# A change to a kernel

A Trainium2 kernel in Tile. Each change is traced through the code before it is run; then its result is given, and at the end why.

## The inputs

From the reference program:

~~~python
D_MODEL = 1024
BATCH = 1
SEQ = 512
DEPTH = 1
CHUNK = 64
Q_BLOCK = 128
EPS = 1e-6
D_FF = 2816
N_MOD = 9
GDN_HEADS = 4
GDN_DK = 128
GDN_DV = 128
CONV_K = 4
MLA_HEADS = 4
MLA_NOPE = 128
MLA_ROPE = 64
MLA_V = 128
MLA_Q_LORA = 384
MLA_KV_LORA = 256
ROPE_BASE = 10000.0
GDN_WIDTH = GDN_HEADS * GDN_DV
MLA_WIDTH = MLA_HEADS * MLA_V
MIX_WIDTH = GDN_WIDTH + MLA_WIDTH
IN_SPLITS = (GDN_HEADS * GDN_DK,
             GDN_HEADS * GDN_DK,
             GDN_WIDTH,
             GDN_WIDTH,
             GDN_HEADS,
             GDN_HEADS,
             MLA_Q_LORA,
             MLA_KV_LORA,
             MLA_ROPE)
N_IN = sum(IN_SPLITS)
IN_OFFSETS = tuple(int(o) for o in np.cumsum(IN_SPLITS)[:-1])
kernel_name = "hybrid_gdn_mla_macaron_adaln_block"
~~~

The reference program's inputs, by name, type and shape:

~~~text
x: float32 [1, 512, 1024]
c: float32 [1, 1024]
positions: int32 [1, 512]
w_ada: float32 [1, 1024, 9216]
b_ada: float32 [1, 9216]
ffn1_w_in: float32 [1, 1024, 5632]
ffn1_w_out: float32 [1, 2816, 1024]
w_in: float32 [1, 1024, 2760]
gdn_conv_w: float32 [1, 4, 1536]
gdn_a_log: float32 [1, 4]
gdn_dt_bias: float32 [1, 4]
gdn_norm_w: float32 [1, 128]
mla_q_norm_w: float32 [1, 384]
mla_w_uq: float32 [1, 384, 768]
mla_kv_norm_w: float32 [1, 256]
mla_w_ukv: float32 [1, 256, 1024]
qkn_q_nope: float32 [1, 128]
qkn_q_rope: float32 [1, 64]
qkn_k_nope: float32 [1, 128]
qkn_k_rope: float32 [1, 64]
mla_out_norm_w: float32 [1, 128]
w_out: float32 [1, 1024, 1024]
ffn2_w_in: float32 [1, 1024, 5632]
ffn2_w_out: float32 [1, 2816, 1024]
~~~

## The kernel

This version passes the check below. Parts that the changes do not touch are left out, as marked.

~~~python
import math
from contextlib import contextmanager
import numpy as np
import concourse.bass as bass
import concourse.tile as tile
from concourse import mybir
from concourse.masks import make_identity
from concourse._compat import with_exitstack
F32 = mybir.dt.float32
F32R = mybir.dt.float32r
I32 = mybir.dt.int32
AF = mybir.ActivationFunctionType
# ... lines 13 to 26 left out
def drain(*gens):
    gens = list(gens)
    while gens:
# ... lines 30 to 32 left out
class Side:
    def __init__(self, wide=1):
        self.todo, self.open, self.wide, self.at = [], [], wide, 0
    def add(self, *gens):
        self.todo.extend(gens)
    def step(self, n=1):
        for _ in range(n):
            while len(self.open) < self.wide and self.todo:
                self.open.append(self.todo.pop(0))
            if not self.open:
                return
            self.at %= len(self.open)
            if next(self.open[self.at], "end") == "end":
                self.open.pop(self.at)
            else:
                self.at += 1
    def flush(self):
        while self.open or self.todo:
            self.step()
class Rates:
    def __init__(self, sides, rates):
        self.sides, self.rates, self.at = sides, rates, 0
    def step(self, n=1):
        self.at += n
        for side, r in zip(self.sides, self.rates):
            side.step(int(self.at * r + .01) - int((self.at - n) * r + .01))
class Block:
# ... lines 60 to 90 left out
    def traced(self):
# ... lines 92 to 94 left out
        found += every[next(k for k in reversed(range(len(every))) if every[k] is last) + 1:]
# ... lines 96 to 108 left out
    def matmuls_in_order(self, after=None):
        self.loose = set()
        with self.traced() as block:
            yield
        for i in block:
            if i.engine == mybir.EngineType.PE and i.name not in self.loose:
                if after:
                    self.follow(i, after)
                after = i.name
        self.last_mm = after
# ... lines 119 to 131 left out
    def rsqrt(self, v, n, y=None, t=None):
        nc = self.nc
        y = self.small(n, "ry", bufs=6) if y is None else y
# ... lines 135 to 137 left out
        t = self.small(n, "rt") if t is None else t
# ... lines 139 to 199 left out
    def prefetch(self, n):
        while len(self.ready) < n and self.specs:
# ... lines 202 to 514 left out
    def ffn1(self):
# ... lines 516 to 525 left out
        def units(f0, f1):
            for f in range(f0, f1):
                ps = []
                for _ in range(2):
# ... lines 530 to 532 left out
                    side.step()
                    ps.append(p)
                side.step(1)
                consts.step()
# ... lines 537 to 545 left out
    def down(self, act, gate, norm):
# ... lines 547 to 566 left out
        for t in range(last):
            if t == 1:
                self.masks()
            for i, _ in enumerate(parts(t, full)):
                side.step((2, 1, 2)[i])
# ... lines 572 to 712 left out
    def ffn2_rest(self, ps):
# ... lines 714 to 722 left out
        tasks, fill = {}, {}
# ... lines 724 to 734 left out
        def down(k0, m, start, rate):
# ... lines 736 to 763 left out
            for t in range(KT):
                for k in range(m):
                    fill.setdefault(at(t * m + k), []).append(lambda t=t, k=k: k_step(t, k))
# ... lines 767 to 845 left out
        for s in range(0, stop + 13):
# ... lines 847 to 850 left out
            for go in fill.pop(s, []):
# ... lines 852 to 854 left out
        assert not fill
# ... lines 856 to 951 left out
    def masks(self):
# ... lines 953 to 958 left out
        g.affine_select(out=self.emask, in_=self.emask, pattern=[[1, P]], compare_op=ALU.is_ge, fill=-200.0, base=0,
                        channel_multiplier=-1)
        self.triu = next(room)
        g.affine_select(out=self.triu, in_=self.ones, pattern=[[1, P]], compare_op=ALU.is_ge, fill=0.0, base=0,
# ... lines 963 to 965 left out
        g.affine_select(out=dv, in_=self.ones.rearrange("p (j i) -> p j i", i=16), pattern=[[-16, 8], [0, 16]],
                        compare_op=ALU.is_ge, fill=0.0, base=0, channel_multiplier=1)
        g.affine_select(out=dv, in_=dv, pattern=[[16, 8], [0, 16]], compare_op=ALU.is_ge, fill=0.0, base=15,
# ... lines 969 to 971 left out
        g.affine_select(out=mv, in_=self.ones.rearrange("p (j i) -> p j i", i=16), pattern=[[-16, 8], [0, 16]],
                        compare_op=ALU.is_ge, fill=0.0, base=-16, channel_multiplier=1)
        g.affine_select(out=mv, in_=mv, pattern=[[16, 8], [0, 16]], compare_op=ALU.is_ge, fill=0.0, base=31,
# ... lines 975 to 981 left out
    def sincos(self, ang):
        nc, v = self.nc, self.nc.vector
        two_pi = 2.0 * math.pi
        cs, rest = [], two_pi
        for bits in (9, 20, 32, 44):
            c = math.floor(rest * 2.0 ** bits) / 2.0 ** bits
            cs.append(c)
            rest -= c
# ... lines 990 to 1034 left out
    def dense_units(self, n, side, steps, finish, tied=False):
        if tied:
            self.prefetch(2)
        for i in range(n):
            u, p = self.ready.pop(0) if tied else self.next_unit(), self.acc()
            for k in range(0, 8, 2):
                self.dense(p, u, self.h, k0=k, k1=k + 2)
                side.step(steps)
# ... lines 1043 to 1049 left out
    def latents(self, nb):
# ... lines 1051 to 1056 left out
        def gather(ps):
            parts, acc = [], None
            for p in ps:
# ... lines 1060 to 1062 left out
                if acc is None:
# ... lines 1064 to 1231 left out
    def squares(self, ft, keep=None):
        nc = self.nc
        ss = self.const([P, 16], s="l2")
        for p in range(NB):
# ... lines 1236 to 1238 left out
            if keep is not None:
# ... lines 1240 to 1325 left out
    def inverse(self, p):
# ... lines 1327 to 1339 left out
        py = self.aux()
# ... lines 1341 to 1352 left out
        py, y = self.aux(), self.slot(s="Y")
# ... lines 1354 to 1380 left out
        py, y = self.aux(), self.slot(s="Y")
# ... lines 1382 to 1393 left out
        self.inv[p] = un
    def solve(self, p, vT):
# ... lines 1396 to 1399 left out
        u = self.inv[p]
# ... lines 1401 to 1407 left out
            self.kd[p] = self.slot(s="kd")
            self.mul(h4(self.kd[p]), h4(kt), self.bc(self.kcd[:, c4], 4), nc.gpsimd)
        yield
        pu = self.aux()
        for h in range(4):
            nc.tensor.matmul(pu[:, hs(h)], u[:, hs(h)], vb[:, hs(h)], start=True, stop=True)
        self.us[p] = self.slot(s="uu")
        nc.scalar.copy(self.us[p], pu)
        yield
        if p == 0:
            self.wk[p] = True
            return
        pw = self.aux()
        for h in range(4):
            nc.tensor.matmul(pw[:, hs(h)], kbg[:, hs(h)], u[:, hs(h)], start=True, stop=True)
        self.wk[p] = self.slot(s="w")
        nc.scalar.copy(self.wk[p], pw)
    def recur(self, p):
        nc = self.nc
        h4 = lambda x: x.rearrange("p (h d) -> p h d", h=4)
        hs = lambda h: slice(h * P, (h + 1) * P)
        S, last = self.S, p == NB - 1
        ts = slice(p * P, (p + 1) * P)
        o = self.slot(s="o")
        if S is None:
            vn = self.us[p]
        else:
            pw = self.aux()
            for h in range(4):
                nc.tensor.matmul(pw[:, hs(h)], self.wk[p][:, hs(h)], S[:, hs(h)], start=True, stop=True)
            vn = self.slot(s="vn")
            nc.vector.tensor_tensor(out=vn, in0=self.us[p], in1=pw, op=ALU.subtract)
            if not last:
                sg = self.slot(s="Sg")
                self.mul(h4(sg), h4(S), self.bc(self.gl[:, 4 * p:4 * p + 4], 4), nc.gpsimd)
            pq = self.aux()
            for h in range(4):
                nc.tensor.matmul(pq[:, hs(h)], self.qT[h][:, ts], S[:, hs(h)], start=True, stop=True)
            for h in range(4):
                nc.scalar.activation(o[:, hs(h)], pq[:, hs(h)], AF.Copy, scale=self.eG[:, 4 * p + h:4 * p + h + 1])
        yield
        if not last:
            pst = self.aux()
            for h in range(4):
                nc.tensor.matmul(pst[:, hs(h)], self.kd[p][:, hs(h)], vn[:, hs(h)], start=True, stop=True)
            self.S = self.slot(s="S")
            if S is None:
                nc.vector.tensor_copy(self.S, pst)
            else:
                nc.vector.tensor_tensor(out=self.S, in0=sg, in1=pst, op=ALU.add)
        po = self.aux()
        for h in range(4):
            nc.tensor.matmul(po[:, hs(h)], self.qk[p][:, hs(h)], vn[:, hs(h)], start=True, stop=True)
        if S is None:
            nc.scalar.copy(o, po)
        else:
            nc.vector.tensor_tensor(out=o, in0=o, in1=po, op=ALU.add)
        self.o[p] = o
        yield
    def gated_out(self, p):
        nc = self.nc
        ss = self.small(4, "gs")
        self.head_squares(self.o[p], ss)
        ve = self.small(4, "ve")
        nc.vector.scalar_tensor_tensor(out=ve, in0=ss, scalar=1.0 / P, in1=self.oe[:, 4 * p:4 * p + 4], op0=ALU.mult,
                                       op1=ALU.add)
        r = self.rsqrt(ve, 4)
        yield
        on = self.head_scale(self.o[p], r)
        yield
        j = self.vcol["gdn_norm_w"]
        pt = self.aux()
        for h in range(4):
            nc.tensor.transpose(pt[:, h * P:(h + 1) * P], on[:, h * P:(h + 1) * P], self.ident)
        m = self.slot(s="mf")
        ts = slice(p * P, (p + 1) * P)
        for h in range(4):
            hs = slice(h * P, (h + 1) * P)
            mh, ml = self.mixed[h]
            nc.vector.scalar_tensor_tensor(out=m[:, hs], in0=pt[:, hs], scalar=self.cwT[:, j:j + 1],
# ... lines 1488 to 1493 stand in the diff
        self.nc.scalar.activation(sq, o, AF.Square)
        self.nc.vector.tensor_reduce(out=ss, in_=sq.rearrange("p (h d) -> p h d", h=4), axis=AX.X, op=ALU.add)
    def head_scale(self, o, r):
        on = self.slot(s="on")
        h4 = lambda x: x.rearrange("p (h d) -> p h d", h=4)
        self.mul(h4(on), h4(o), self.bc(r, 4))
        return on
    def head_tiles(self, tiles, gain):
        pt = self.aux()
        for b in range(NB):
            self.nc.tensor.transpose(pt[:, b * P:(b + 1) * P], tiles[b], self.ident)
        t = self.slot(s="nT")
        self.nc.scalar.activation(t, pt, AF.Copy, scale=gain)
        return t
    def prep_q(self, q):
        nc = self.nc
        room = self.slot(s="sq3")
        s3, ve = room[:, :48], room[:, 48:80]
        for b in range(NB):
            for g in range(2):
                c = 6 * (2 * b + g)
                s = self.slot(s="aqq")
                nc.scalar.activation(s[:, :384], q[b][g][:, :384], AF.Square)
                nc.vector.tensor_reduce(out=s3[:, c:c + 6], in_=s[:, :384].rearrange("p (e d) -> p e d", e=6), axis=AX.X,
                                        op=ALU.add)
            if b % 2:
                yield
        s3 = s3.rearrange("p (q e) -> p q e", e=3)
        nc.vector.tensor_tensor(out=ve[:, :16], in0=s3[:, :, 0], in1=s3[:, :, 1], op=ALU.add)
        nc.vector.tensor_scalar(out=ve[:, :16], in0=ve[:, :16], scalar1=1.0 / 128, scalar2=EPS, op0=ALU.mult, op1=ALU.add)
        nc.vector.tensor_scalar(out=ve[:, 16:], in0=s3[:, :, 2], scalar1=1.0 / 64, scalar2=EPS, op0=ALU.mult, op1=ALU.add)
        r = self.rsqrt(ve, 32, room[:, 80:112], room[:, 112:144])
        rqn, rqr = r[:, :16], r[:, 16:]
        qr = []
        for b in range(0, NB, 2):
            x = self.slot(s="qrx").rearrange("p (b h c) -> p b h c", b=2, h=4)
            for e in range(2):
                for g in range(2):
                    qv = q[b + e][g][:, :384].rearrange("p (h d) -> p h d", h=2)[:, :, 128:]
                    c = 4 * (b + e) + 2 * g
                    self.mul(x[:, e, 2 * g:2 * g + 2, :], qv, self.bc(rqr[:, c:c + 2], 2, 64))
            o = self.slot(s="qro")
            tb = lambda t: t[:, b:b + 2, :].unsqueeze(2).to_broadcast([P, 2, 4, 64])
            self.rope(o.rearrange("p (b h c) -> p b h c", b=2, h=4), x, tb(self.rope_c["q"]), tb(self.rope_s["q"]))
            qr += [o[:, :256], o[:, 256:]]
            yield
        for g in range(2):
            pt = self.aux()
            for b in range(NB):
                nc.tensor.transpose(pt[:, b * P:(b + 1) * P], qr[b][:, g * P:(g + 1) * P], self.ident)
            t = self.slot(s="qrT")
            nc.scalar.copy(t, pt)
            self.qrT.append(t)
        for b in range(NB):
            for g in range(2):
                for e in range(2):
                    qv, c = q[b][g][:, 192 * e:192 * e + P], 4 * b + 2 * g + e
                    nc.scalar.activation(qv, qv, AF.Copy, scale=rqn[:, c:c + 1])
        yield
        for h in range(4):
            c = (h % 2) * 192
            self.qnT.append(self.head_tiles([q[b][h // 2][:, c:c + P] for b in range(NB)], self.gqn))
            yield
    def prep_k(self, kn):
        nc = self.nc
        sk_n = self.const([P, 16], s="skn")
        kr = self.kab[:, :288].rearrange("p (b c) -> p b c", b=NB)[:, :, :64]
        s = self.slot(s="krq")
        sv = s[:, :256].rearrange("p (b c) -> p b c", b=NB)
        nc.scalar.activation(sv, kr, AF.Square)
        ss = self.small(4, "krs")
        nc.vector.tensor_reduce(out=ss, in_=sv, axis=AX.X, op=ALU.add)
        rr = self.rms_cols(ss, 4, 64)
        kx = self.slot(s="krx")
        xv = kx[:, :256].rearrange("p (b c) -> p b c", b=NB)
        self.mul(xv, kr, self.bc(rr, 4, 64))
        ko = self.slot(s="kro")
        ov = ko.rearrange("p (b e c) -> p b e c", b=NB, e=2)
        self.rope(ov[:, :, 0, :], xv, self.rope_c["k"], self.rope_s["k"])
        nc.vector.tensor_copy(ov[:, :, 1, :], ov[:, :, 0, :])
# ... lines 1574 to 1605 left out
    def attend(self, i, g, v):
# ... lines 1607 to 1611 left out
        for p, h in zip(ps, heads):
            if self.ao[h] is None:
                self.ao[h] = self.slot(s="ao")
                self.al[h] = self.const([P, NB], s="al")
            nc.tensor.matmul(p[:, :n], self.qnT[h][:, ts], self.knT[h][:, :n], start=True, stop=False)
        for e, p in enumerate(ps):
            rp = slice(64 * e, 64 * e + 64)
            nc.tensor.matmul(p[:, :n], self.qrT[g][rp, ts], self.krT[rp, :n], start=False, stop=True,
                             tile_position=(64 * e, 0))
        pr = []
        for p, h in zip(ps, heads):
            nc.vector.memset(p[0:64, n - 64:n], -1.0e30)
            m = self.small(1, "mx")
            nc.vector.tensor_reduce(out=m, in_=p[:, :n], axis=AX.X, op=ALU.max, negate=True)
            pr.append(self.slot(s="pr"))
            self.table(pr[-1][:, :n], p[:, :n], AF.Exp, bias=m, accum_out=self.al[h][:, i:i + 1])
        yield
        both = 2 * n <= NT
        pT = []
        for e in range(2):
            if e == 0 or not both:
                pt = self.aux()
            at = e * n if both else 0
            for b in range(i + 1):
                nc.tensor.transpose(pt[:, at + b * P:at + (b + 1) * P], pr[e][:, b * P:(b + 1) * P], self.ident)
            if both and e == 0:
                continue
            t = self.slot(s="pT")
            nc.scalar.copy(t[:, :at + n], pt[:, :at + n])
            pT += [t[:, :n], t[:, n:]] if both else [t]
            yield
        po = self.aux()
        for e, h in enumerate(heads):
            for b in range(i + 1):
                nc.tensor.matmul(po[:, e * P:(e + 1) * P], pT[e][:, b * P:(b + 1) * P], v[b][:, h * P:(h + 1) * P],
                                 start=(b == 0), stop=(b == i))
            nc.scalar.copy(self.ao[h][:, ts], po[:, e * P:(e + 1) * P])
            yield
        self.left[g] -= 1
        if self.left[g] == 0:
            for h in heads:
                yield from self.attended(h)
                yield
    def attended(self, h):
        nc = self.nc
        ss, ve = self.small(4, "as"), self.small(4, "ve")
        nc.vector.scalar_tensor_tensor(out=ve, in0=self.al[h], scalar=EPS, in1=self.al[h], op0=ALU.mult, op1=ALU.mult)
        self.head_squares(self.ao[h], ss)
        nc.vector.scalar_tensor_tensor(out=ve, in0=ss, scalar=1.0 / P, in1=ve, op0=ALU.mult, op1=ALU.add)
        r = self.rsqrt(ve, 4)
        yield
        on = self.head_scale(self.ao[h], r)
        pt = self.aux()
        for i in range(NB):
            nc.tensor.transpose(pt[:, i * P:(i + 1) * P], on[:, i * P:(i + 1) * P], self.ident)
        yield
        j = self.vcol["mla_out_norm_w"]
        gain = self.cwT[:, j:j + 1]
        mh, ml = self.mixed[4 + h] = self.slot(F32R, "mh"), self.slot(F32R, "ml")
        nc.scalar.activation(mh, pt, AF.Copy, scale=gain)
        nc.vector.scalar_tensor_tensor(out=ml, in0=pt, scalar=gain, in1=mh.bitcast(F32), op0=ALU.mult, op1=ALU.subtract)
    def mixer(self, nb):
        nc, tc = self.nc, self.tc
        lat = self.latents(nb)
        self.dp = self.ctx.enter_context(tc.tile_pool(name="dp", bufs=1, space=bass.MemoryType.DRAM))
        sides = chain, deltas, att = Side(), Side(), Side()
        self.q = self.kv = None
        chain.add(self.lifts(*lat))
        self.ao, self.al, self.left, self.mixed = [None] * 4, [None] * 4, [NB] * 2, [None] * 8
        self.zT, kT, qT, vT = [], [], [], []
        def z_done(i, p):
            z = self.slot(s="z")
            done = nc.scalar.copy(z, p).ins
            self.zT.append(z)
            return done
        def conv_done(ct0, dst):
            def f(i, p):
                dst.append(self.conv(p, ct0 + i))
            return f
        def silu(tiles):
            for t in tiles:
# ... lines 1693 to 1699 stand in the diff
                yield
            yield from self.prep_q(self.q)
            while self.kv is None:
                yield
            k, v = self.kv
            yield from self.prep_k(k)
            att.wide = 2
            att.add(*(self.attend(i, g, v) for g in range(2) for i in range(NB)))
        att.add(prepared())
        self.dense_units(4, Rates(sides, (1, 0, 0.25)), 1, conv_done(4, kT))
        chain.flush()
        silu(kT)
        def bases():
            yield from self.base_blocks()
            inv = Side(wide=4)
            inv.add(*(self.inverse(p) for p in range(NB)))
            while inv.open or inv.todo:
                inv.step()
                yield
        chain.add(self.delta_k(kT), self.delta_a(kT), bases())
        self.dense_units(4, Rates(sides, (0.75, 0, 1.5)), 1, conv_done(0, qT))
        silu(qT)
        deltas.add(self.delta_qk(kT, qT), self.delta_q(qT))
        self.dense_units(4, Rates(sides, (0.75, 0.5, 1)), 1, conv_done(8, vT))
        silu(vT)
        def solving():
            solves = Side(wide=2)
            solves.add(*(self.solve(p, vT) for p in range(NB)))
            while solves.open or solves.todo:
                solves.step(2)
                yield
        chain.add(solving())
        self.dense_units(4, Rates(sides, (1, 0.75, 2)), 1, z_done, True)
        silu(self.zT)
        accum = self.slot(s="na")
        fill = Side()
        def others():
            while att.open or att.todo:
                att.step()
                yield
# ... lines 1740 to 1755 stand in the diff
            gated = Side(wide=NB)
            for p in range(NB):
                while self.wk[p] is None:
                    loosely(chain, 1)
                for _ in self.recur(p):
                    loosely(chain, 2)
                    loosely(rest, 4)
                    if not rest.open and not rest.todo:
                        fill.step(3)
                    gated.step(2)
                gated.add(self.gated_out(p))
# ... lines 1767 to 1773 stand in the diff
            while rest.open or rest.todo:
                loosely(rest, 1)
            fill.step(4)
            gated.flush()
            fill.flush()
            self.new_h()
            self.tm = [self.slot(s="tm") for _ in range(KT)]
            drain(self.out_half(1, accum, na))
            drain(na)
        return self.norm_half(1, accum, 6, True)
    def out_attended(self):
        nc = self.nc
        for t in range(KT):
            if t % 2 == 0:
                u = self.next_unit(ahead=1)
            p = self.acc()
            for k in range(4):
                self.dense(p, u[t % 2], self.mixed[4:], k0=k, k1=k + 1, last=3)
                if k < 3:
                    yield
            nc.vector.scalar_tensor_tensor(out=self.xT[t], in0=p, scalar=self.mod[5][:, t:t + 1], in1=self.xT[t],
                                           op0=ALU.mult, op1=ALU.add)
            yield
    def out_half(self, half, accum, na=None):
        nc = self.nc
        ts = slice(half * HALF, half * HALF + HALF)
        if half == 0:
            self.wide = []
        for t in range(KT):
            if half == 0 and t % 2 == 0:
                self.wide.append(self.next_unit(ahead=1 if t < 6 else 0))
            if half == 1 and t > 0 and t % 2 == 0:
                self.prefetch(t // 2)
            p = self.acc()
            self.dense(p, self.wide[t // 2][t % 2], self.mixed, ts, k1=4, last=3)
            yield
            nc.vector.scalar_tensor_tensor(out=self.xT[t][:, ts], in0=p[:, ts], scalar=self.mod[5][:, t:t + 1],
                                           in1=self.xT[t][:, ts], op0=ALU.mult, op1=ALU.add)
            self.square_in(t, ts, accum)
            if na and t in (1, 2, 5):
                next(na, None)
@with_exitstack
def tile_block(ctx, tc, ins, out):
    k = Block(ctx, tc, ins, out)
    k.plan_units()
    k.setup()
    act = k.ffn1()
    nb = k.down(act, k.mod[2], 3)
    nb = k.mixer(nb)
    k.late_exit()
    k.ffn2(nb)
_INS = ['x', 'c', 'positions', 'w_ada', 'b_ada', 'ffn1_w_in', 'ffn1_w_out', 'w_in', 'gdn_conv_w', 'gdn_a_log',
        'gdn_dt_bias', 'gdn_norm_w', 'mla_q_norm_w', 'mla_w_uq', 'mla_kv_norm_w', 'mla_w_ukv', 'qkn_q_nope',
        'qkn_q_rope', 'qkn_k_nope', 'qkn_k_rope', 'mla_out_norm_w', 'w_out', 'ffn2_w_in', 'ffn2_w_out']
def kernel(**inputs):
    import numpy as _np
    import concourse.bacc as _bacc
    from concourse.bass_utils import run_bass_kernel_spmd as _run
    nc = _bacc.Bacc("TRN2", target_bir_lowering=False, num_devices=1)
    arrays, ins = {}, {}
    for name in _INS:
        a = _np.ascontiguousarray(inputs[name])
        arrays[f"in_{name}"] = a
        ins[name] = nc.dram_tensor(f"in_{name}", a.shape, mybir.dt.from_np(a.dtype), kind="ExternalInput").ap()
    out = nc.dram_tensor("out_x", (1, NT, D), F32, kind="ExternalOutput").ap()
    with tile.TileContext(nc) as tc:
        tile_block(tc, ins, out)
    r = _run(nc, [arrays], core_ids=[0])
    return r.results[0]["out_x"]
~~~

## The check

Each version is built for the chip and then run in the instruction-level simulator with its race detector on. The run must end, and the outputs must be finite and agree with the reference within bounds. A version can fail by a data race, a semaphore race, a deadlock, NaN or inf, wrong values, a read of memory that it has not written, or a refusal by the build. The simulator fills memory that was never written with NaN and refuses most reads of bytes that still belong to an earlier tile. Tile gives a tile its slot at its first write; tiles of one tag take their slots in the order in which the code first writes them, while other ready work may be reordered; a deadlock over slots is found when the kernel is built. The race detector takes semaphore waits and drains, with what follows from them, as order. Queue order serves between TensorE's matmuls and transposes, except in the row-tile case below; on another engine it does not order a compute instruction's write after an earlier compute instruction's read, whatever the distance. It also counts as data races, when nothing orders them, two engines on one PSUM bank and 32-partition quadrant, reads included; two matmuls from different row tiles of one tiling mode into one bank and quadrant; and two Pool instructions in which different Q7 cores both read or both write the same 16 partitions, the cores being counted from each operand's start partition. A wait on an engine's compute instruction covers its earlier compute instructions. Most reads of SBUF or PSUM bytes last written under another tensor's name are refused, padding included.

## Change 1, to the kernel above

~~~diff
--- before.py
+++ after.py
@@ -1488,6 +1488,7 @@
                                            in1=self.zT[h][:, ts], op0=ALU.mult, op1=ALU.mult)
             nc.scalar.copy(mh[:, ts], m[:, hs])
             nc.vector.tensor_tensor(out=ml[:, ts], in0=m[:, hs], in1=mh[:, ts].bitcast(F32), op=ALU.subtract)
+        self.gated += 1
         yield
     def head_squares(self, o, ss):
         sq = self.slot(s="hn")
@@ -1693,7 +1694,7 @@
                 self.table(t, t, AF.Silu)
         self.inv = [None] * NB
         self.kd, self.us, self.o, self.wk = ([None] * NB for _ in range(4))
-        self.S = None
+        self.S, self.gated = None, 0
         def prepared():
             self.qrT, self.qnT, self.knT = [], [], []
             while self.q is None:
@@ -1740,16 +1741,19 @@
             fill.add(self.out_attended())
         rest = Side(wide=3)
         rest.add(others())
-        while self.wk[1] is None or deltas.open or deltas.todo:
-            chain.step(2)
-            deltas.step()
-            rest.step(4)
-            if not rest.open and not rest.todo:
-                fill.step(1)
         def loosely(side, n):
             with self.traced() as block:
                 side.step(n)
             self.loose.update(i.name for i in block)
+        with self.matmuls_in_order():
+            turn = 0
+            while self.wk[1] is None or deltas.open or deltas.todo:
+                chain.step(1)
+                loosely(deltas, 1)
+                loosely(rest, 4)
+                turn += 1
+                if not rest.open and not rest.todo and (self.inv[-1] is None or turn % 2):
+                    fill.step(1)
         na = self.norm_half(0, accum, 6, True)
         self.mixed[:4] = [(self.slot(F32R, "mh"), self.slot(F32R, "ml")) for _ in range(4)]
         with self.matmuls_in_order():
@@ -1767,7 +1771,7 @@
                 gated.step()
                 if p == 1:
                     def half():
-                        while len(gated.todo) + len(gated.open) > 2:
+                        while self.gated < 2:
                             yield
                         yield from self.out_half(0, accum)
                     fill.add(half())
~~~

### Trace

1. The diff in its order.
 - `gated_out` gains `self.gated += 1` before its last `yield`. This is a Python counter and touches no memory.
 - `mixer` sets `self.S, self.gated = None, 0`.
 - The first loop after `rest.add(others())` moves below `loosely` and into `matmuls_in_order()`. `chain.step(2)` becomes `chain.step(1)`, `deltas` and `rest` go through `loosely`, and `fill.step(1)` gains a `turn` condition. The order in which aux, acc and slot tiles are first written changes, and new PE order edges appear.
 - `half()` waits on `self.gated < 2` instead of a count of open generators. This moves the first read of `self.mixed[:4]`.

2. Names. `self.gated = 0` is set in `mixer` before any `gated_out` is built. The local `gated = Side(wide=NB)` is a different name from the attribute. `loosely` uses `self.loose`, which `matmuls_in_order` creates with `self.loose = set()` on entry, and the moved loop calls `loosely` only inside that block. The second block clears the set again, and by then the first block has already applied its edges at exit. Both names are sound.

3. Does the counter mean that tiles 0 and 1 are done? `gated_out` has three yields, so its third step writes `mh[:, ts]` and `ml[:, ts]` for four heads and then increments. For p=0, `gated.step()` gives g0 its step 1. For p=1, `recur(1)` yields twice and each trip runs `gated.step(2)`, so g0 takes steps 2 and 3 (count 1) and then ends. g1 is added and takes step 1. For p=2, trip 1: `fill.step(3)` may meet `half()`, the count is 1, and it only yields. `gated.step(2)` then carries g1 through steps 2 and 3, so the count is 2. From trip 2 on, `out_half(0, ...)` may run. It reads `ts = 0:256`, which is columns 0:128 from g0 and 128:256 from g1, both traced already. g2 is added only after p=2, so it cannot supply the second count.

4. What would the old condition have done? After p=1, `gated` holds only g1, so `1 > 2` is false and `half()` would start at once if `fill` had already passed `out_attended`. The new loop lets `fill` run earlier, so that case becomes reachable: columns 128:256 would be read before their write was traced. The replaced line `while self.gated < 2` is what shuts it out.

5. Can `half()` spin for ever? `fill.flush()` follows `gated.flush()`, at which point the count is 4. Before that, `fill` is stepped only by finite counts. No endless loop in Python.

6. Does the first loop end? `chain.step(1)` runs `solving()`, which steps the solves by two per turn. `solve(1)` reaches `self.wk[p] = self.slot(s="w")`. `deltas` gets one step a turn as before. `turn` rises each trip, and `self.inv[-1] is None or turn % 2` only thins `fill`. An exhausted side returns from `step` through `if not self.open: return`. The loop ends.

7. `fill` in the loop holds only `out_attended`, since `half` is added later. It starts when `rest` is empty, that is, when `others()` has ended with `att.open` and `att.todo` empty. Each group's last `attend` runs `attended(h)`, so `self.mixed[4:]` is filled in all four places before `self.dense(p, u[t % 2], self.mixed[4:], ...)`. `self.mixed[:4]` is still None then, but is not touched. It is assigned after the loop and before the first `gated_out`. Eight tiles of four steps each (three yields in k plus one) give 32 steps. If they all fit in the first loop, the later `fill.step` calls on an empty side do nothing until `half` is added.

8. `xT` updates: `out_attended` writes the full width and `out_half(0)` the left half. Both sit in `fill`, whose width is 1, so the trace order of the read-modify-write is unchanged. Both go through DVE on named tiles, which Tile tracks. `accum` is written by `square_in` in `out_half` only, after step 3's gate, and is drained through `na` at the end as before.

9. The new PE edges. The block at exit walks PE instructions in trace order and calls `self.follow(i, after)` for those not loose. Every edge points backward in the trace, so alone they form no cycle. They add restriction and remove no semaphore wait. No wait was tied to the removed lines. Row tiles apart, a missing dependency, and thus a race, cannot come from the added order here.

10. Could the edges close a cycle through slots? A cycle needs a tile whose slot waits on a reader traced later that is itself ordered behind that tile's own matmul. PSUM tiles held across yields by loose generators: `po` in `attend` (half e=0, `yield`, half e=1) and `pt` in `attended` (written, `yield`, then read). Their transposes and matmuls go through `loosely(rest, 4)`, so the new block gives them no edge to a chain matmul. `deltas` is loose too. In `solve`, `pu` and `pw` are written and copied within one step.

11. Ordered holders: `out_attended` keeps `p = self.acc()` over four steps. Of the printed chain code, `solve` uses `self.aux()` only, so chain matmuls between those steps need no acc tile there. An acc tile waits only for an earlier `scalar_tensor_tensor`, traced earlier. `inverse` keeps `py` and `Y` tiles perhaps across yields with four generators open; its body is left out. A cycle there would need a loose aux tile waiting on a `py` whose last matmul was ordered behind a `fill` matmul, which needs the attention finished. `fill` begins only after all of `rest` is traced, so for a tile of `rest` this needs `py` held from before that tile until after a `fill` matmul, with no other aux slot coming free. The printed lines do not show that.

12. Slot space. A slower chain against four `rest` steps means q, `ao` and `pr` tiles are released earlier in the chain's progress, while `vT` and the inverse tiles live longer. The `mh` and `ml` tiles of heads 4 to 7 are used up sooner, because `out_attended` advances before `self.mixed[:4]` is taken. The total cannot be formed, since the pool size is left out. Direction: mixed, not plainly upward.

13. Weight units: `next_unit(ahead=1)` is still called from the single `fill`, before `self.wide` gathers four units in `out_half`. The order of units is therefore the same as before.

14. PSUM row tiles: `attend` writes `p` with `tile_position=(64 * e, 0)`, each e into its own tile. The new block leaves those matmuls loose, so their mutual placement has the same dependencies as before.

15. Weighing. No data read has moved ahead of its write. The riskiest moved read is `out_half(0)` on `mixed[:4]` columns 128:256, closed by `while self.gated < 2`. The remaining risk is a slot deadlock through unseen `inverse` holdings and the new PE order. It is possible but not indicated. The expected result is a pass.

Verdict before the run: it passes the check (chance of passing: 80 in 100).

### Result

The version passed the check.

## Why change 1 passed

A near version read memory that it had not written, or went out of bounds:

~~~text
RuntimeError: Attempt to read data for sbuf tensor mh1173_5844 (id: 938) accessed memory that's potentially conflicting with
  - vn768_4041 (line 78, id: 666)
  - T1135_5670 (line 78, id: 918)
~~~

From that version to this one:

~~~diff
--- before.py
+++ after.py
@@ -1489,4 +1489,5 @@
             nc.scalar.copy(mh[:, ts], m[:, hs])
             nc.vector.tensor_tensor(out=ml[:, ts], in0=m[:, hs], in1=mh[:, ts].bitcast(F32), op=ALU.subtract)
+        self.gated += 1
         yield
     def head_squares(self, o, ss):
@@ -1694,5 +1695,5 @@
         self.inv = [None] * NB
         self.kd, self.us, self.o, self.wk = ([None] * NB for _ in range(4))
-        self.S = None
+        self.S, self.gated = None, 0
         def prepared():
             self.qrT, self.qnT, self.knT = [], [], []
@@ -1771,5 +1772,5 @@
                 if p == 1:
                     def half():
-                        while len(gated.todo) + len(gated.open) > 2:
+                        while self.gated < 2:
                             yield
                         yield from self.out_half(0, accum)
~~~

The easiest place to break is the first `out_half(0, accum)`, whose `dense` reads `self.mixed[:4]` over `ts`; the use of `HALF` suggests columns 0:256. Columns 128:256 are written only in the third step of `gated_out(1)`. After p=1 that generator has had one step. In p=2, trip 1, `fill.step(3)` comes before `gated.step(2)`.

The old test, `len(gated.todo) + len(gated.open) > 2`, sees one open generator and lets the read through once `out_attended` is out of the way. That read is then traced ahead of the write, so no dependency orders it after the write. `while self.gated < 2` holds it until `self.gated += 1` has run twice, which first happens in p=2, trip 1, after the `fill` step.

The near version differs only in this counter and test. Its message is a read of `mh1173_5844` over bytes of `vn768_4041` and `T1135_5670`: an `mh` tile read where only earlier slot holders had written. The columns named here are likely, since the message gives none. In the kernel before the change, the slower advance of `fill` likely hid the weak test (not run). The deciding rule, that most reads of bytes that still belong to an earlier tile are refused, comes from the stated check and the message.

On a chip. No chip run of this version is shown, and a pass in the simulator leaves that open.

The trace in hindsight. The forecast was right. Steps 3 and 4 decided it: the count of one after p=1, two after p=2 trip 1, and the old test `1 > 2` failing, all recount correctly. One clause of step 11 is false: an acc tile does not wait only for an earlier `scalar_tensor_tensor`, since `dense_units` also takes `self.acc()` and `z_done` reads that tile with `nc.scalar.copy`. That reader is also traced earlier, so the step's conclusion stands. The near version's refusal confirms that step 4's case is reached. The pass settles steps 10 to 12: the new PE edges close no slot cycle at build, and space suffices. Steps 11 and 12 rested on the left-out `inverse` body and pool size, and said so; step 3 took the range 0:256 of `out_half(0)` from a left-out `HALF`.

To carry over. When a change lets a filler generator run earlier, check that its gate counts finished writers of the tiles it reads, not generators still open, because one not yet added or only begun passes such a test.
